# A change to a kernel

A Trainium2 kernel in Tile for eight cores. Each change is traced through the code before it is run; then its result is given, and at the end why.

## The inputs

From the reference program:

~~~python
D_MODEL = 2048
BATCH = 1
SEQ = 1024
DEPTH = 1
CHUNK = 64
D_MIX = D_MODEL
ATTN_WIDTH = D_MIX // 2
SSD_WIDTH = D_MIX - ATTN_WIDTH
ATTN_HEAD_DIM = 128
ATTN_Q_HEADS = ATTN_WIDTH // ATTN_HEAD_DIM
ATTN_KV_HEADS = 2
ROPE_THETA = 500000.0
ROPE_PARTIAL_DIV = 4
IDX_HEADS = 16
IDX_HEAD_DIM = 64
IDX_TOPK_MAX = 256
Q_BLOCK = 128
SSD_HEAD_DIM = 64
SSD_HEADS = SSD_WIDTH // SSD_HEAD_DIM
SSD_GROUPS = 4
SSD_HEADS_PER_GROUP = SSD_HEADS // SSD_GROUPS
SSD_STATE = 128
SSD_CONV = 4
SSD_CHUNK = CHUNK
SSD_XBC_WIDTH = SSD_WIDTH + 2 * SSD_GROUPS * SSD_STATE
DEEPNORM_ALPHA = (2.0 * DEPTH) ** 0.25
DEEPNORM_BETA = (8.0 * DEPTH) ** -0.25
LN_EPS = 1e-5
RMS_EPS = 1e-5
IN_WIDTHS = (
    ATTN_Q_HEADS * ATTN_HEAD_DIM,
    ATTN_KV_HEADS * ATTN_HEAD_DIM,
    ATTN_KV_HEADS * ATTN_HEAD_DIM,
    ATTN_WIDTH,
    IDX_HEADS * IDX_HEAD_DIM,
    IDX_HEAD_DIM,
    IDX_HEADS,
    SSD_WIDTH,
    SSD_XBC_WIDTH,
    SSD_HEADS,
)
IN_TOTAL = sum(IN_WIDTHS)
VALUE_COL = 2
def setup_float32(seed: int = 0) -> dict:
    key = jax.random.key(0)
    ks = jax.random.split(key, 12)
    x = jax.random.normal(ks[0], (BATCH, SEQ, D_MODEL), jnp.float32)
    blk_keys = jax.random.split(ks[1], len(IN_WIDTHS))
    blocks = []
    for j, w in enumerate(IN_WIDTHS):
        scale = D_MODEL ** -0.5 * (DEEPNORM_BETA if j == VALUE_COL else 1.0)
        blocks.append(jax.random.normal(blk_keys[j], (DEPTH, D_MODEL, w), jnp.float32) * scale)
    w_in = jnp.concatenate(blocks, axis=-1)
    w_out = jax.random.normal(ks[2], (DEPTH, D_MIX, D_MODEL), jnp.float32) * (D_MIX ** -0.5 * DEEPNORM_BETA)
    conv_w = jax.random.normal(ks[3], (DEPTH, SSD_CONV, SSD_XBC_WIDTH), jnp.float32) * SSD_CONV ** -0.5
    conv_b = 0.01 * jax.random.normal(ks[4], (DEPTH, SSD_XBC_WIDTH), jnp.float32)
    u = jax.random.uniform(ks[5], (DEPTH, SSD_HEADS), jnp.float32)
    dt0 = jnp.exp(u * (math.log(0.1) - math.log(0.001)) + math.log(0.001))
    dt_bias = dt0 + jnp.log(-jnp.expm1(-dt0))
    a_log = jnp.log(jax.random.uniform(ks[6], (DEPTH, SSD_HEADS), jnp.float32, 1.0, 16.0))
    d_skip = 1.0 + 0.1 * jax.random.normal(ks[7], (DEPTH, SSD_HEADS), jnp.float32)
    ssd_norm_w = 1.0 + 0.1 * jax.random.normal(ks[8], (DEPTH, SSD_WIDTH), jnp.float32)
    ln_g = 1.0 + 0.1 * jax.random.normal(ks[9], (DEPTH, D_MODEL), jnp.float32)
    ln_b = 0.01 * jax.random.normal(ks[10], (DEPTH, D_MODEL), jnp.float32)
    return {"x": x, "w_in": w_in, "w_out": w_out, "conv_w": conv_w, "conv_b": conv_b,
            "dt_bias": dt_bias, "a_log": a_log, "d_skip": d_skip, "ssd_norm_w": ssd_norm_w,
            "ln_g": ln_g, "ln_b": ln_b}
def setup_float32(seed=0):
    import zlib
    import numpy as np
    out = dict(_drawn_inputs(seed))
    spreads = {}
    factors = {'conv_b': 8.0, 'd_skip': 2.76, 'ln_b': 5.739}
    for name, (base, spread) in spreads.items():
        noise = np.random.default_rng([zlib.crc32(name.encode()), seed]).standard_normal(out[name].shape)
        drawn = base * np.exp(spread * noise) if base else spread * noise
        out[name] = __import__('jax').numpy.asarray(drawn.astype(out[name].dtype))
    for name, factor in factors.items():
        out[name] = (out[name] * factor).astype(out[name].dtype)
    return out
def setup_inputs():
    return {k: jnp.asarray(v).astype(jnp.bfloat16) for k, v in setup_float32(0).items()}
~~~

## The kernel

This version passes the check below.

~~~python
import numpy as np
import ml_dtypes
from concourse import bass, mybir
from concourse.kernels.custom_comms.operand import DstId, remote_transfer
from concourse.kernels.custom_comms.mesh import (
    tile_mesh_allgather_device,
    tile_mesh_alltoall_device,
)
from concourse.libnrt import (
    TRN2_NUM_CORES_PER_NODE,
    PhysicalAddress,
    get_dma_mask_from_physical,
    logical_to_physical_core_id,
)
F32 = mybir.dt.float32
BF16 = mybir.dt.bfloat16
FP16 = mybir.dt.float16
ACT = mybir.ActivationFunctionType
ALU = mybir.AluOpType
AX = mybir.AxisListType
GROUPS = [list(range(8))]
SHARD8 = ("core_a", "core_b", "hbm")
SEQ = 1024
D = 2048
KT = 16
THETA = 500000.0
TOPK = 256
N_BISECT = 18
NEG = -1.0e30
ALPHA = 2.0 ** 0.25
LN_EPS = 1e-5
RMS_EPS = 1e-5
C_Q, C_K, C_ZA, C_QI, C_KI, C_ZS, C_XBC, C_DT = 0, 1024, 1536, 2560, 3584, 3664, 4688, 6736
def input_shard_spec():
    return {
        "dt_bias": (None, SHARD8),
        "a_log": (None, SHARD8),
        "d_skip": (None, SHARD8),
    }
def _angles(dim):
    rot = dim // 4
    half = rot // 2
    inv = (np.float32(THETA) ** (-np.arange(half, dtype=np.float32) * np.float32(2.0) / np.float32(rot))).astype(np.float32)
    ang = np.arange(SEQ, dtype=np.float32)[:, None] * inv[None, :]
    return np.cos(ang).astype(np.float32), np.sin(ang).astype(np.float32)
def _constants():
    bf = ml_dtypes.bfloat16
    ck, sk = _angles(128)
    ci, si = _angles(64)
    row_tab = np.concatenate([ck, sk, ci, si], axis=1).astype(np.float32)
    tab_q = np.zeros((128, 2, SEQ), np.float32)
    tab_q[:, 0] = 1.0
    tab_q[0:16, 0], tab_q[16:32, 0] = ck.T, ck.T
    tab_q[0:16, 1], tab_q[16:32, 1] = -sk.T, sk.T
    tab_i = np.zeros((128, 2, SEQ), np.float32)
    tab_i[:, 0] = 1.0
    for o in (0, 64):
        tab_i[o:o + 8, 0], tab_i[o + 8:o + 16, 0] = ci.T, ci.T
        tab_i[o:o + 8, 1], tab_i[o + 8:o + 16, 1] = -si.T, si.T
    ident = np.eye(128)
    swap_q = np.zeros((128, 128))
    for m in range(32):
        swap_q[(m + 16) % 32, m] = 1.0
    swap_i = np.zeros((128, 128))
    for o in (0, 64):
        for m in range(16):
            swap_i[o + (m + 8) % 16, o + m] = 1.0
    k = np.arange(128)
    upper = (k[:, None] <= k[None, :]).astype(np.float32)
    after = (k[:, None] > k[None, :]).astype(np.float32)
    ones = np.ones((128, 128))
    mats = np.stack([ident, swap_q, swap_i, upper, after, ones], axis=1).astype(bf)
    chunk = np.arange(SEQ) // 64
    adm = np.where(chunk[None, :] <= chunk[:, None], 0.0, NEG).astype(bf)
    pow2 = np.broadcast_to(2.0 ** -np.arange(1, N_BISECT + 1), (128, N_BISECT)).astype(np.float32)
    return row_tab, tab_q.astype(np.float16), tab_i.astype(np.float16), mats, adm, np.ascontiguousarray(pow2)
def kernel(tc, ins, outs):
    nc = tc.nc
    out = outs[0]
    x, w_in, w_out = ins["x"], ins["w_in"], ins["w_out"]
    row_tab_np, tab_q_np, tab_i_np, mats_np, adm_np, pow2_np = _constants()
    row_tab_d = nc.inline_tensor(row_tab_np, name="c_row_tab")
    tab_q_d = nc.inline_tensor(tab_q_np, name="c_tab_q")
    tab_i_d = nc.inline_tensor(tab_i_np, name="c_tab_i")
    mats_d = nc.inline_tensor(mats_np, name="c_mats")
    adm_d = nc.inline_tensor(adm_np, name="c_adm")
    pow2_d = nc.inline_tensor(pow2_np, name="c_pow2")
    pid = nc.sync.partition_id()
    vpid = nc.vector.partition_id()
    row0 = pid * 128
    grp = (pid // 2) * 128
    with (
        tc.sbuf_pool(name="main", bufs=1) as sb,
        tc.psum_pool(name="wide", bufs=2) as pw,
        tc.psum_pool(name="narrow", bufs=4) as pn,
        nc.allow_non_contiguous_dma(reason="small parameter vectors"),
    ):
        def wide(dtype=F32, shape=(128, 1024)):
            return pw.tile(list(shape), dtype, tag="wide", name="wide")
        def nar(shape=(128, 512), dtype=F32):
            return pn.tile(list(shape), dtype, tag="nar", name="nar")
        def wcols(c0, n):
            return w_in[0, :, c0:c0 + n].rearrange("(t p) c -> p t c", p=128)
        xT = sb.tile([128, KT, SEQ], BF16, name="xT", tag="big", bufs=2)
        xo = sb.tile([128, KT, 128], BF16, name="xo", tag="xo")
        mats = sb.tile([128, 6, 128], BF16, name="mats")
        ident, swap_q, swap_i, upper, after, ones = (mats[:, i, :] for i in range(6))
        rtab = sb.tile([128, 48], F32, name="rtab")
        w_ms = sb.tile([128, KT, 96], BF16, name="w_ms", tag="w_ms")
        def load_x(b):
            nc.sync.dma_start_transpose(out=xT[:, :, b * 128:(b + 1) * 128], in_=x[0, b * 128:(b + 1) * 128, :])
        def wblock(col):
            wb = sb.tile([128, KT, 128], BF16, name="wb", tag="wb", bufs=4)
            nc.sync.dma_start(out=wb[:], in_=w_in[0, :, bass.ds(col, 128)].rearrange("(t p) c -> p t c", p=128))
            return wb
        def load_tab(src):
            t = sb.tile([128, 2, SEQ], FP16, name="tab", tag="tab")
            nc.sync.dma_start(out=t[:], in_=src[:])
            return t
        w_qi = wblock(C_QI + row0)
        for b in range(2):
            load_x(b)
        w_xs = wblock(C_XBC + row0)
        for b in range(2, 5):
            load_x(b)
        nc.sync.dma_start(out=w_ms[:, :, 0:80], in_=wcols(C_KI, 80))
        nc.sync.dma_start(out=w_ms[:, :, 80:96], in_=wcols(C_DT, 16))
        nc.sync.dma_start_transpose(out=xo[:], in_=x[0, bass.ds(row0, 128), :])
        nc.sync.dma_start(out=mats[:], in_=mats_d[:])
        nc.sync.dma_start(out=rtab[:], in_=row_tab_d[bass.ds(row0, 128), :])
        for b in range(5, 8):
            load_x(b)
        tab_i = load_tab(tab_i_d)
        def project(wb, cols=512):
            for h in range(2):
                ps = nar()
                n = 512 // cols
                for j in range(n):
                    for t in range(KT):
                        o = h * 512 + j * cols
                        nc.tensor.matmul(ps[:, j * cols:(j + 1) * cols], wb[:, t, :], xT[:, t, o:o + cols],
                                         start=t == 0 and j == 0, stop=t == KT - 1, skip_group_check=n > 1)
                yield slice(h * 512, (h + 1) * 512), ps
        def rope_half(sl, ps, tab, swap, dst, rows):
            raw = dst if rows < 128 else sb.tile([128, 512], BF16, name="raw", tag="raw", bufs=2)[:]
            nc.scalar.copy(raw, ps[:])
            t1 = sb.tile([128, 512], F32, name="rt1", tag="f2", bufs=2)
            t2 = sb.tile([128, 512], F32, name="rt2", tag="f2", bufs=2)
            nc.vector.tensor_mul(t2[0:rows], ps[0:rows, :], tab[0:rows, 0, sl])
            sw = nar()
            nc.tensor.matmul(sw[:], swap, raw, start=True, stop=True)
            nc.vector.tensor_mul(t1[0:rows], sw[0:rows], tab[0:rows, 1, sl])
            nc.vector.tensor_add(dst[0:rows], t1[0:rows], t2[0:rows])
        qi_s = sb.tile([128, 8, 128], BF16, name="qi_s", tag="qis")
        qi = sb.tile([128, 8, 128], BF16, name="qi", tag="qi")
        qi_f = qi_s[:].rearrange("p a b -> p (a b)")
        for sl, ps in project(w_qi, 256):
            rope_half(sl, ps, tab_i, swap_i, qi_f[:, sl], 128)
        def rope_rows(ps3, dst3, nh, half, cs, sn):
            shp = [128, nh, half]
            c_, s_ = cs.unsqueeze(1).to_broadcast(shp), sn.unsqueeze(1).to_broadcast(shp)
            x1, x2 = ps3[:, :, 0:half], ps3[:, :, half:2 * half]
            a = sb.tile([128, 4, nh, half], F32, name=f"rope{half}")
            nc.vector.tensor_mul(a[:, 0], x1, c_)
            nc.vector.tensor_mul(a[:, 1], x2, s_)
            nc.vector.tensor_mul(a[:, 2], x2, c_)
            nc.vector.tensor_mul(a[:, 3], x1, s_)
            nc.vector.tensor_sub(dst3[:, :, 0:half], a[:, 0], a[:, 1])
            nc.vector.tensor_add(dst3[:, :, half:2 * half], a[:, 2], a[:, 3])
        ms_ps = nar()
        for t in range(KT):
            nc.tensor.matmul(ms_ps[:, 0:96], xo[:, t, :], w_ms[:, t, :], start=t == 0, stop=t == KT - 1)
        ag1 = sb.tile([128, 160], BF16, name="ag1")
        ev1 = sb.tile([128, 8, 160], BF16, name="ev1")
        kr = sb.tile([128, 3, 128], BF16, name="kr")
        ki3 = ms_ps[:, 0:64].unsqueeze(1)
        kd3 = kr[:, 0, 0:64].unsqueeze(1)
        nc.scalar.copy(kd3[:, :, 16:64], ki3[:, :, 16:64])
        rope_rows(ki3, kd3, 1, 8, rtab[:, 32:40], rtab[:, 40:48])
        nc.vector.tensor_copy(kr[:, 0, 64:128], kr[:, 0, 0:64])
        nc.scalar.copy(ag1[:, 128:144], ms_ps[:, 80:96])
        nc.vector.tensor_sub(ag1[:, 144:160], ms_ps[:, 80:96], ag1[:, 128:144])
        widx = sb.tile([128, 16], F32, name="widx")
        nc.scalar.copy(widx[:], ms_ps[:, 64:80])
        kt_ps = nar((128, 1024), BF16)
        nc.tensor.transpose(kt_ps[:, 0:128], kr[:, 0, :], ident)
        nc.scalar.copy(ag1[:, 0:128], kt_ps[:, 0:128])
        tile_mesh_allgather_device(tc, ev1[:], ag1[:], "R p f -> S p R f", replica_groups=GROUPS)
        tile_mesh_alltoall_device(tc, qi[:], qi_s[:], replica_groups=GROUPS)
        wabs = sb.tile([128, 16], F32, name="wabs")
        nc.vector.scalar_tensor_tensor(wabs[:], widx[:], -1.0, widx[:], ALU.mult, ALU.max)
        wsgn = sb.tile([128, 16], F32, name="wsgn")
        nc.vector.tensor_scalar(wsgn[:], widx[:], 0.0, 2.0, ALU.is_ge, ALU.mult)
        nc.vector.tensor_scalar(wsgn[:], wsgn[:], 1.0, None, ALU.subtract)
        dsgn = sb.tile([128, 16, 128], BF16, name="dsgn", tag="t4", bufs=4)
        for h in range(16):
            nc.vector.tensor_scalar(dsgn[:, h, :], ident, wsgn[:, h:h + 1], None, ALU.mult)
        adm = sb.tile([128, SEQ], BF16, name="adm", tag="adm")
        nc.sync.dma_start(out=adm[:], in_=adm_d[bass.ds(row0, 128), :])
        pow2 = sb.tile([128, N_BISECT], F32, name="pow2")
        nc.sync.dma_start(out=pow2[:], in_=pow2_d[:])
        sc = wide()
        for c in range(8):
            prs = []
            for hh in range(2):
                for h in range(2):
                    p = nar()
                    sl = slice(hh * 64, hh * 64 + 64)
                    nc.tensor.matmul(p[:].rearrange("p (r s) -> p r s", r=4), qi[sl, c, :],
                                     ev1[sl, 4 * h:4 * h + 4, 0:128], start=True, stop=True)
                    prs.append(p)
            for j, p in enumerate(prs):
                hh, h = j // 2, j % 2
                head = 2 * c + hh
                r = sb.tile([128, 512], BF16, name="relu", tag="P", bufs=4)
                if (4 * c + j) % 5 < 3:
                    nc.scalar.activation(r[:], p[:], ACT.Relu, scale=wabs[:, head:head + 1])
                else:
                    nc.vector.tensor_scalar(r[:], p[:], 0.0, wabs[:, head:head + 1], ALU.max, ALU.mult)
                nc.tensor.matmul(sc[:, h * 512:(h + 1) * 512], dsgn[:, head, :], r[:], start=head == 0, stop=head == 15)
        scs = sb.tile([128, SEQ], F32, name="scs", tag="f4", bufs=3)
        st = sb.tile([128, 8], F32, name="st")
        hi, lo, rng, thr, cnt, d = (st[:, i:i + 1] for i in range(6))
        nc.vector.tensor_reduce(lo, sc[:], AX.X, ALU.min)
        nc.vector.tensor_reduce(hi, sc[:], AX.X, ALU.max)
        nc.vector.tensor_add(scs[:], sc[:], adm[:])
        nc.vector.tensor_sub(rng, hi, lo)
        wk = sb.tile([128, N_BISECT], F32, name="wk")
        nc.vector.tensor_scalar(wk[:], pow2[:], rng, None, ALU.mult)
        nc.vector.tensor_add(thr, lo, wk[:, 0:1])
        junk = sb.tile([128, SEQ], BF16, name="junk", tag="adm")
        for k in range(N_BISECT):
            nc.vector.tensor_scalar(junk[:], scs[:], thr, 0.0, ALU.is_ge, ALU.add, accum_out=cnt)
            nc.vector.tensor_scalar(d, cnt, float(TOPK) - 0.5, 0.5, ALU.is_ge, ALU.subtract)
            nc.vector.scalar_tensor_tensor(thr, d, wk[:, k:k + 1], thr, ALU.mult, ALU.add)
        nc.vector.scalar_tensor_tensor(thr, wk[:, N_BISECT - 1:N_BISECT], -0.5, thr, ALU.mult, ALU.add)
        mb = sb.tile([128, SEQ], BF16, name="mb", tag="w_ms")
        nc.vector.tensor_scalar(mb[:], scs[:], thr, NEG, ALU.is_lt, ALU.mult)
        cw = sb.tile([128, 3, 5], BF16, name="cw")
        for i, c0 in enumerate((row0, grp + 1024, grp + 1536)):
            nc.sync.dma_start(out=cw[:, i, 0:4], in_=ins["conv_w"][0, :, bass.ds(c0, 128)].rearrange("k c -> c k"))
            nc.sync.dma_start(out=cw[:, i, 4:5], in_=ins["conv_b"][0, bass.ds(c0, 128)].unsqueeze(1))
        hp = sb.tile([128, 4], BF16, name="hp")
        nc.sync.dma_start(out=hp[:, 0:2], in_=ins["dt_bias"][0:1, :].to_broadcast([128, 2]))
        nc.sync.dma_start(out=hp[:, 2:4], in_=ins["a_log"][0:1, :].to_broadcast([128, 2]))
        dsk = sb.tile([128, 1], BF16, name="dsk")
        for h in range(2):
            nc.sync.dma_start(out=dsk[h * 64:(h + 1) * 64, :], in_=ins["d_skip"][0:1, h:h + 1].to_broadcast([64, 1]))
        nw = sb.tile([128, 8], BF16, name="nw")
        nc.sync.dma_start(out=nw[:], in_=ins["ssd_norm_w"][0, :].rearrange("(c p) -> p c", p=128))
        def conv_block(i, wb):
            u = sb.tile([128, SEQ + 4], F32, name="u", tag="u", bufs=2)
            nc.vector.memset(u[:, 0:4], 0.0)
            y = sb.tile([128, SEQ], F32, name="y", tag="f4", bufs=3)
            o = sb.tile([128, SEQ], BF16, name=f"conv{i}")
            for sl, ps in project(wb, 256 if i == 0 else 512):
                a = sl.start
                nc.scalar.copy(u[:, 4 + a:516 + a], ps[:])
                nc.vector.tensor_scalar(y[:, sl], u[:, a + 1:a + 513], cw[:, i, 0:1], cw[:, i, 4:5], ALU.mult, ALU.add)
                for k in range(1, 4):
                    nc.vector.scalar_tensor_tensor(y[:, sl], u[:, a + 1 + k:a + 513 + k], cw[:, i, k:k + 1], y[:, sl], ALU.mult, ALU.add)
                nc.scalar.activation(o[:, sl], y[:, sl], ACT.Silu)
            return o
        xsT = conv_block(0, w_xs)
        BT = conv_block(1, wblock(C_XBC + 1024 + grp))
        CT = conv_block(2, wblock(C_XBC + 1536 + grp))
        zsT = sb.tile([128, SEQ], BF16, name="zsT")
        for sl, ps in project(wblock(C_ZS + row0)):
            nc.scalar.activation(zsT[:, sl], ps[:], ACT.Silu)
        qz_s = sb.tile([128, 8, 256], BF16, name="qz_s", tag="qs")
        qz = sb.tile([128, 8, 256], BF16, name="qz")
        for sl, ps in project(wblock(C_ZA + row0)):
            nc.scalar.activation(qz_s[:, sl.start // 128:sl.stop // 128, 128:256], ps[:].rearrange("p (s r) -> p s r", s=4), ACT.Silu)
        w_kv = sb.tile([128, KT, 512], BF16, name="w_kv", tag="w_kv")
        nc.sync.dma_start(out=w_kv[:], in_=wcols(C_K, 512))
        kv_ps = nar()
        for t in range(KT):
            nc.tensor.matmul(kv_ps[:], xo[:, t, :], w_kv[:, t, :], start=t == 0, stop=t == KT - 1)
        ag2 = sb.tile([128, 512], BF16, name="ag2")
        every = sb.tile([128, 8, 512], BF16, name="every")
        k3 = kv_ps[:, 0:256].rearrange("p (g d) -> p g d", g=2)
        nc.scalar.copy(kr[:, 1:3, 32:128], k3[:, :, 32:128])
        rope_rows(k3, kr[:, 1:3, :], 2, 16, rtab[:, 0:16], rtab[:, 16:32])
        nc.scalar.copy(ag2[:, 256:512], kv_ps[:, 256:512])
        kt2 = nar((128, 1024), BF16)
        for i in range(2):
            nc.tensor.transpose(kt2[:, i * 128:(i + 1) * 128], kr[:, 1 + i, :], ident)
        nc.scalar.copy(ag2[:, 0:256], kt2[:, 0:256])
        tile_mesh_allgather_device(tc, every[:], ag2[:], "R p f -> S p R f", replica_groups=GROUPS)
        tab_q = load_tab(tab_q_d)
        q_sb = sb.tile([128, SEQ], BF16, name="q_sb", tag="b2a", bufs=3)
        for sl, ps in project(wblock(C_Q + row0)):
            rope_half(sl, ps, tab_q, swap_q, q_sb[:, sl], 32)
            nc.vector.tensor_copy(qz_s[:, sl.start // 128:sl.stop // 128, 0:128], q_sb[:, sl].rearrange("p (s r) -> p s r", s=4))
        tile_mesh_alltoall_device(tc, qz[:], qz_s[:], replica_groups=GROUPS)
        sdt = sb.tile([128, 8, 2], F32, name="sdt")
        nc.vector.tensor_add(sdt[:], ev1[:, :, 128:144][:, :, bass.ds(vpid * 2, 2)],
                             ev1[:, :, 144:160][:, :, bass.ds(vpid * 2, 2)])
        def s16t(nm, dtype=F32):
            return sb.tile([128, 8, 2], dtype, name=nm)
        xb, en, lnv, dt, da = s16t("xb"), s16t("en"), s16t("lnv"), s16t("dt"), s16t("da")
        nc.vector.tensor_add(xb[:], sdt[:], hp[:, 0:2].unsqueeze(1).to_broadcast([128, 8, 2]))
        nc.vector.scalar_tensor_tensor(en[:], xb[:], -1.0, xb[:], ALU.mult, ALU.min)
        nc.scalar.activation(en[:], en[:], ACT.Exp)
        nc.scalar.activation(lnv[:], en[:], ACT.Ln, bias=1.0)
        nc.vector.scalar_tensor_tensor(dt[:], xb[:], 0.0, lnv[:], ALU.max, ALU.add)
        nega = sb.tile([128, 2], F32, name="nega")
        nc.scalar.activation(nega[:], hp[:, 2:4], ACT.Exp)
        nc.vector.tensor_scalar(nega[:], nega[:], -1.0, None, ALU.mult)
        nc.vector.tensor_mul(da[:], dt[:], nega[:].unsqueeze(1).to_broadcast([128, 8, 2]))
        dah, dal = s16t("dah", BF16), s16t("dal", BF16)
        nc.vector.tensor_copy(dah[:], da[:])
        nc.vector.tensor_sub(dal[:], da[:], dah[:])
        def t4(nm):
            return sb.tile([128, 16, 128], BF16, name=nm, tag="t4", bufs=4)
        rh, rl, L, E = t4("rh"), t4("rl"), t4("L"), t4("E")
        ub = upper.unsqueeze(1).to_broadcast([128, 16, 128])
        for dst, src in ((rh, dah), (rl, dal)):
            nc.gpsimd.tensor_mul(dst[:], ub, src[:].rearrange("p r h -> p (r h)").unsqueeze(2).to_broadcast([128, 16, 128]))
        cdec, decs = s16t("cdec"), s16t("decs")
        cdf, dcf = cdec[:].rearrange("p r h -> p (r h)"), decs[:].rearrange("p r h -> p (r h)")
        for mat, dst, last in ((after, L, dcf), (ones, E, cdf)):
            for j in range(4):
                p = nar()
                sl = slice(4 * j, 4 * j + 4)
                p3 = p[:].rearrange("p (a l) -> p a l", a=4)
                nc.tensor.matmul(p3, mat, rh[:, sl, :], start=True, stop=False)
                nc.tensor.matmul(p3, mat, rl[:, sl, :], start=False, stop=True)
                nc.scalar.activation(dst[:, sl, :], p3, ACT.Exp)
                nc.scalar.activation(last[:, sl], p3[:, :, 127:128].squeeze(2), ACT.Exp)
        xs_ps, b_ps = nar((128, 1024), BF16), nar((128, 1024), BF16)
        for r in range(8):
            sl = slice(r * 128, (r + 1) * 128)
            nc.tensor.transpose(xs_ps[:, sl], xsT[:, sl], ident)
            nc.tensor.transpose(b_ps[:, sl], BT[:, sl], ident)
        xdt = sb.tile([128, 16, 64], BF16, name="xdt", tag="qi")
        xdd = sb.tile([128, 16, 64], BF16, name="xdd")
        Br = sb.tile([128, 8, 128], BF16, name="Br", tag="qis2")
        bc16 = [128, 16, 64]
        nc.vector.tensor_mul(xdt[:], xs_ps[:].rearrange("p (a d) -> p a d", a=16),
                             dt[:].rearrange("p r h -> p (r h)").unsqueeze(2).to_broadcast(bc16))
        nc.vector.tensor_mul(xdd[:], xdt[:], dcf.unsqueeze(2).to_broadcast(bc16))
        nc.scalar.copy(Br[:].rearrange("p a b -> p (a b)"), b_ps[:])
        CE, M = t4("CE"), t4("M")
        CT4 = CT[:].rearrange("p (r l) -> p r l", r=8)
        for h in range(2):
            nc.vector.tensor_mul(CE[:].rearrange("p (r h) l -> p r h l", h=2)[:, :, h, :], CT4,
                                 E[:].rearrange("p (r h) l -> p r h l", h=2)[:, :, h, :])
        cb = wide()
        for r in range(8):
            sl = slice(r * 128, (r + 1) * 128)
            nc.tensor.matmul(cb[:, sl], BT[:, sl], CT[:, sl], start=r % 4 == 0, stop=True, skip_group_check=True)
        cbm = sb.tile([128, 8, 128], BF16, name="cbm", tag="b2a", bufs=3)
        nc.vector.tensor_mul(cbm[:], cb[:].rearrange("p (r l) -> p r l", r=8), upper.unsqueeze(1).to_broadcast([128, 8, 128]))
        for h in range(2):
            nc.vector.tensor_mul(M[:].rearrange("p (r h) l -> p r h l", h=2)[:, :, h, :], cbm[:],
                                 L[:].rearrange("p (r h) l -> p r h l", h=2)[:, :, h, :])
        sts = wide()
        for r in range(8):
            nc.tensor.matmul(sts[:, r * 128:(r + 1) * 128], Br[:, r, :], xdd[:, 2 * r:2 * r + 2, :].rearrange("p h d -> p (h d)"),
                             start=r % 4 == 0, stop=True, skip_group_check=True)
        hst = sb.tile([128, 8, 128], F32, name="hst", tag="f4", bufs=3)
        hb = sb.tile([128, 8, 128], BF16, name="hb", tag="b2a", bufs=3)
        nc.vector.tensor_copy(hst[:, 0, :], sts[:, 0:128])
        for r in range(1, 7):
            for h in range(2):
                sl = slice(h * 64, (h + 1) * 64)
                nc.vector.scalar_tensor_tensor(hst[:, r, sl], hst[:, r - 1, sl], cdec[:, r, h:h + 1],
                                               sts[:, r * 128 + h * 64:r * 128 + (h + 1) * 64], ALU.mult, ALU.add)
        nc.scalar.copy(hb[:, 0:7, :], hst[:, 0:7, :])
        yps = wide()
        for r in range(8):
            for h in range(2):
                o = yps[h * 64:(h + 1) * 64, r * 128:(r + 1) * 128]
                nc.tensor.matmul(o, xdt[:, 2 * r + h, :], M[:, 2 * r + h, :], start=r % 4 == 0, stop=r == 0, skip_group_check=True)
                if r:
                    nc.tensor.matmul(o, hb[:, r - 1, h * 64:(h + 1) * 64], CE[:, 2 * r + h, :], start=False, stop=True, skip_group_check=True)
        yt = sb.tile([128, SEQ], BF16, name="yt", tag="b2a", bufs=3)
        nc.vector.scalar_tensor_tensor(yt[:], xsT[:], dsk[:, 0:1], yps[:], ALU.mult, ALU.add)
        g_s = sb.tile([128, 8, 128], BF16, name="g_s", tag="qis")
        gg = sb.tile([128, 8, 128], BF16, name="gg")
        nc.vector.tensor_mul(g_s[:].rearrange("p a b -> p (a b)"), yt[:], zsT[:])
        tile_mesh_alltoall_device(tc, gg[:], g_s[:], replica_groups=GROUPS)
        gsq = sb.tile([128, 8, 128], BF16, name="gsq", tag="b2a", bufs=3)
        nc.vector.tensor_mul(gsq[:], gg[:], gg[:])
        rs_ps = nar()
        for c in range(8):
            nc.tensor.matmul(rs_ps[:, (c // 2) * 128:(c // 2 + 1) * 128], ones, gsq[:, c, :], start=c == 0, stop=c % 2 == 1,
                             skip_group_check=True)
        rs = sb.tile([128, 4, 128], F32, name="rs", tag="b2a", bufs=3)
        epst = sb.tile([128, 2], F32, name="epst")
        nc.vector.memset(epst[:, 0:1], RMS_EPS)
        nc.vector.memset(epst[:, 1:2], LN_EPS)
        rs2 = rs[:].rearrange("p a b -> p (a b)")
        nc.scalar.activation(rs2, rs_ps[:], ACT.Ln, bias=epst[:, 0:1], scale=1.0 / 256.0)
        nc.scalar.activation(rs2, rs2, ACT.Exp, scale=-0.5)
        mix = sb.tile([128, 16, 128], BF16, name="mix", tag="xo")
        for i in range(2):
            nc.vector.tensor_mul(mix[:, 8 + i:16:2, :], gg[:, i:8:2, :], rs[:])
        nc.vector.tensor_mul(mix[:, 8:16, :], mix[:, 8:16, :], nw[:].unsqueeze(2).to_broadcast([128, 8, 128]))
        wo = []
        for i in range(2):
            w = sb.tile([128, 8, D], BF16, name=f"wo{i}", tag="big", bufs=2)
            for j in range(2):
                nc.sync.dma_start(out=w[:, 4 * j:4 * j + 4, :],
                                  in_=w_out[0, (8 - 8 * i) * 128 + j * 512:(8 - 8 * i) * 128 + (j + 1) * 512, :].rearrange("(t p) c -> p t c", p=128))
            wo.append(w)
        xr = sb.tile([128, D], BF16, name="xr", tag="wb", bufs=4)
        nc.sync.dma_start(out=xr[:], in_=x[0, bass.ds(row0, 128), :])
        lng = sb.tile([128, D], BF16, name="lng", tag="wb", bufs=4)
        lnb = sb.tile([128, D], BF16, name="lnb", tag="wb", bufs=4)
        nc.sync.dma_start(out=lng[:], in_=ins["ln_g"][0:1, :].to_broadcast([128, D]))
        nc.sync.dma_start(out=lnb[:], in_=ins["ln_b"][0:1, :].to_broadcast([128, D]))
        hres = [sb.tile([128, 2, 512], F32, name=f"hres{i}", tag="u", bufs=2) for i in range(2)]
        for n in range(4):
            o = nar()
            for i in range(8):
                nc.tensor.matmul(o[:], mix[:, 8 + i, :], wo[0][:, i, n * 512:(n + 1) * 512], start=i == 0, stop=i == 7)
            nc.vector.scalar_tensor_tensor(hres[n // 2][:, n % 2, :], xr[:, n * 512:(n + 1) * 512], ALPHA, o[:], ALU.mult, ALU.add)
        sums = sb.tile([128, 8], F32, name="sums")
        rsum = sb.tile([128, 8], F32, name="rsum")
        nmax = sb.tile([128, 8], F32, name="nmax")
        pT = sb.tile([128, 8, 8, 128], BF16, name="pT", tag="w_kv")
        scale = 128.0 ** -0.5
        for g in range(2):
            for r in range(4):
                h = 4 * g + r
                S = wide()
                for half in range(2):
                    nc.tensor.matmul(S[:, half * 512:(half + 1) * 512].rearrange("p (r s) -> p r s", r=4), qz[:, h, 0:128],
                                     every[:, 4 * half:4 * half + 4, 128 * g:128 + 128 * g], start=True, stop=True)
                sm = sb.tile([128, SEQ], F32, name="sm", tag="f4", bufs=3)
                nc.vector.tensor_tensor_reduce(out=sm[:], in0=S[:], in1=mb[:], op0=ALU.add, op1=ALU.max, scale=scale,
                                               scalar=-3.0e38, accum_out=nmax[:, h:h + 1])
                nc.vector.tensor_scalar(nmax[:, h:h + 1], nmax[:, h:h + 1], -1.0, None, ALU.mult)
                P = sb.tile([128, SEQ], BF16, name="P", tag="P", bufs=4)
                nc.scalar.activation(P[:], sm[:], ACT.Exp, bias=nmax[:, h:h + 1], accum_out=sums[:, h:h + 1])
                nc.vector.reciprocal(rsum[:, h:h + 1], sums[:, h:h + 1])
                nc.vector.tensor_scalar(P[:], P[:], rsum[:, h:h + 1], None, ALU.mult)
                tp = nar((128, 1024), BF16)
                for b in range(8):
                    nc.tensor.transpose(tp[:, b * 128:(b + 1) * 128], P[:, b * 128:(b + 1) * 128], ident)
                tp3 = tp[:].rearrange("p (b q) -> p b q", b=8)
                if h % 2:
                    nc.vector.tensor_copy(pT[:, :, h, :], tp3)
                else:
                    nc.scalar.copy(pT[:, :, h, :], tp3)
            ov = nar()
            for b in range(8):
                nc.tensor.matmul(ov[:].rearrange("p (r q) -> p r q", r=4), every[:, b, 256 + 128 * g:384 + 128 * g],
                                 pT[:, b, 4 * g:4 * g + 4, :], start=b == 0, stop=b == 7)
            nc.vector.tensor_mul(mix[:, 4 * g:4 * g + 4, :], ov[:].rearrange("p (r q) -> p r q", r=4), qz[:, 4 * g:4 * g + 4, 128:256])
        bst = sb.tile([128, 4, 6], F32, name="bst")
        for n in range(4):
            o = nar()
            hn = hres[n // 2][:, n % 2, :]
            for i in range(8):
                nc.tensor.matmul(o[:], mix[:, i, :], wo[1][:, i, n * 512:(n + 1) * 512], start=i == 0, stop=i == 7)
            nc.vector.tensor_add(hn, hn, o[:])
            nc.vector.bn_stats(bst[:, n, :], hn)
        mv = sb.tile([128, 4], F32, name="mv")
        nc.vector.bn_aggr(mv[:, 0:2], bst[:].rearrange("p a b -> p (a b)"))
        nc.scalar.activation(mv[:, 2:3], mv[:, 1:2], ACT.Ln, bias=epst[:, 1:2])
        nc.scalar.activation(mv[:, 2:3], mv[:, 2:3], ACT.Exp, scale=-0.5)
        nc.vector.scalar_tensor_tensor(mv[:, 3:4], mv[:, 0:1], -1.0, mv[:, 2:3], ALU.mult, ALU.mult)
        res = sb.tile([128, D], BF16, name="res", tag="qs")
        for n in range(4):
            sl = slice(n * 512, (n + 1) * 512)
            t = sb.tile([128, 512], BF16, name="lnt", tag="raw", bufs=2)
            nc.scalar.activation(t[:], hres[n // 2][:, n % 2, :], ACT.Identity, bias=mv[:, 3:4], scale=mv[:, 2:3])
            nc.vector.tensor_mul(t[:], t[:], lng[:, sl])
            nc.vector.tensor_add(res[:, sl], t[:], lnb[:, sl])
        full = sb.tile([128, 2, 8, 1024], BF16, name="full", tag="big", bufs=2)
        for i in range(2):
            nc.sync.dma_start(out=out[0, 0:128, i * 1024:(i + 1) * 1024], in_=res[:, i * 1024:(i + 1) * 1024], cond=pid < 1)
        with tc.collective(replica_groups=GROUPS, shared_outs=[full[:]], sems=2, alternate_barrier_sems=True) as tcc:
            for arm in tc.SwitchCoreId([mybir.EngineType.Pool], n=2 * TRN2_NUM_CORES_PER_NODE):
                rank = arm.logical % 8
                root = arm.logical - rank
                phys = [logical_to_physical_core_id((root + r) % TRN2_NUM_CORES_PER_NODE, arm.node_id_4, trn_type="TRN2") for r in range(8)]
                assert phys[rank] == arm.pa.phys
                masks = [get_dma_mask_from_physical(phys[r], phys[0]) for r in range(8)]
                if rank:
                    to = PhysicalAddress.from_phys(phys[0])
                    for i in range(2):
                        tcc.remote_dma_fused([remote_transfer(
                            dst_ids=[DstId(rid=to.rid, pnc=to.pnc)], dma_engine_mask=masks[rank],
                            remote_sem=tcc.sems[i].sem, src=res[:, i * 1024:(i + 1) * 1024], dst=full[:, i, rank, :])])
                else:
                    tcc.wait_entry_barrier(synchronizes=[])
                    for i in range(2):
                        tcc.wait_inc(tcc.sems[i], sum(m.bit_count() for m in masks[1:]), acquire=[full[:, i, 1:8, :]])
        for i in range(2):
            nc.sync.dma_start(out=out[0, 128:1024, i * 1024:(i + 1) * 1024].rearrange("(r p) f -> p r f", p=128),
                              in_=full[:, i, 1:8, :], cond=pid < 1)
~~~

## The check

Each version is built for the chip and then run in the instruction-level simulator with its race detector on. The run must end, and the outputs must be finite and agree with the reference within bounds. A version can fail by a data race, a semaphore race, a deadlock, NaN or inf, wrong values, a read of memory that it has not written, or a refusal by the build. The simulator fills memory that was never written with NaN and refuses most reads of bytes that still belong to an earlier tile. Tile gives a tile its slot at its first write; tiles of one tag take their slots in the order in which the code first writes them, while other ready work may be reordered; a deadlock over slots is found when the kernel is built. The race detector takes semaphore waits and drains, with what follows from them, as order. Queue order serves between TensorE's matmuls and transposes, except in the row-tile case below; on another engine it does not order a compute instruction's write after an earlier compute instruction's read, whatever the distance. It also counts as data races, when nothing orders them, two engines on one PSUM bank and 32-partition quadrant, reads included; two matmuls from different row tiles of one tiling mode into one bank and quadrant; and two Pool instructions in which different Q7 cores both read or both write the same 16 partitions, the cores being counted from each operand's start partition. A wait on an engine's compute instruction covers its earlier compute instructions. Most reads of SBUF or PSUM bytes last written under another tensor's name are refused, padding included.

## Change 1, to the kernel above

~~~diff
--- before.py
+++ after.py
@@ -1,11 +1,8 @@
+from contextlib import ExitStack
 import numpy as np
 import ml_dtypes
 from concourse import bass, mybir
 from concourse.kernels.custom_comms.operand import DstId, remote_transfer
-from concourse.kernels.custom_comms.mesh import (
-    tile_mesh_allgather_device,
-    tile_mesh_alltoall_device,
-)
 from concourse.libnrt import (
     TRN2_NUM_CORES_PER_NODE,
     PhysicalAddress,
@@ -94,6 +91,7 @@
         tc.psum_pool(name="wide", bufs=2) as pw,
         tc.psum_pool(name="narrow", bufs=4) as pn,
         nc.allow_non_contiguous_dma(reason="small parameter vectors"),
+        ExitStack() as cc_stack,
     ):
         def wide(dtype=F32, shape=(128, 1024)):
             return pw.tile(list(shape), dtype, tag="wide", name="wide")
@@ -101,36 +99,67 @@
             return pn.tile(list(shape), dtype, tag="nar", name="nar")
         def wcols(c0, n):
             return w_in[0, :, c0:c0 + n].rearrange("(t p) c -> p t c", p=128)
+        def hold(inst, gate):
+            tc.add_manual_dep(inst.ins, gate.ins.name,
+                              mybir.DependencyInfo(mybir.DependencyClass.Sync, mybir.DependencyReason.DATA),
+                              reason="leave the DMA engines to the exchanges")
+        qi = sb.tile([128, 8, 128], BF16, name="qi", tag="qi")
+        ev1 = sb.tile([128, 8, 160], BF16, name="ev1")
+        every = sb.tile([128, 8, 512], BF16, name="every")
+        qz = sb.tile([128, 8, 256], BF16, name="qz")
+        gg = sb.tile([128, 8, 128], BF16, name="gg")
+        cc = cc_stack.enter_context(tc.collective(
+            replica_groups=GROUPS, shared_outs=[qi[:], ev1[:], every[:], qz[:], gg[:]], sems=5))
+        slots = iter(cc.sems)
+        def allgather(dst, src):
+            sem = next(slots)
+            cc.wait_inc(sem, cc.remote_dma_broadcast_einops(dst[:], src[:], remote_sem=sem, repeat="R p f -> S p R f"), acquire=[dst[:]])
+        def alltoall(dst, src):
+            sem = next(slots)
+            cc.wait_inc(sem, cc.remote_dma_broadcast_einops(dst[:], src[:], remote_sem=sem, rearrange="R P S F -> S P R F"), acquire=[dst[:]])
         xT = sb.tile([128, KT, SEQ], BF16, name="xT", tag="big", bufs=2)
         xo = sb.tile([128, KT, 128], BF16, name="xo", tag="xo")
         mats = sb.tile([128, 6, 128], BF16, name="mats")
-        ident, swap_q, swap_i, upper, after, ones = (mats[:, i, :] for i in range(6))
+        ident, swap_q, swap_i, upper, later, ones = (mats[:, i, :] for i in range(6))
         rtab = sb.tile([128, 48], F32, name="rtab")
         w_ms = sb.tile([128, KT, 96], BF16, name="w_ms", tag="w_ms")
         def load_x(b):
             nc.sync.dma_start_transpose(out=xT[:, :, b * 128:(b + 1) * 128], in_=x[0, b * 128:(b + 1) * 128, :])
-        def wblock(col):
+        def wblock(col, gate=None):
             wb = sb.tile([128, KT, 128], BF16, name="wb", tag="wb", bufs=4)
-            nc.sync.dma_start(out=wb[:], in_=w_in[0, :, bass.ds(col, 128)].rearrange("(t p) c -> p t c", p=128))
+            ld = nc.sync.dma_start(out=wb[:], in_=w_in[0, :, bass.ds(col, 128)].rearrange("(t p) c -> p t c", p=128))
+            if gate is not None:
+                hold(ld, gate)
             return wb
-        def load_tab(src):
-            t = sb.tile([128, 2, SEQ], FP16, name="tab", tag="tab")
-            nc.sync.dma_start(out=t[:], in_=src[:])
-            return t
         w_qi = wblock(C_QI + row0)
         for b in range(2):
             load_x(b)
         w_xs = wblock(C_XBC + row0)
-        for b in range(2, 5):
+        for b in range(2, 8):
             load_x(b)
+        nc.sync.dma_start(out=mats[:], in_=mats_d[:])
+        tab_i = sb.tile([128, 2, SEQ], FP16, name="tab_i", tag="tab")
+        nc.gpsimd.memset(tab_i[:, 0, :], 1.0)
+        nc.gpsimd.memset(tab_i[:, 1, :], 0.0)
+        for o in (0, 64):
+            nc.sync.dma_start(out=tab_i[o:o + 16], in_=tab_i_d[o:o + 16])
         nc.sync.dma_start(out=w_ms[:, :, 0:80], in_=wcols(C_KI, 80))
         nc.sync.dma_start(out=w_ms[:, :, 80:96], in_=wcols(C_DT, 16))
-        nc.sync.dma_start_transpose(out=xo[:], in_=x[0, bass.ds(row0, 128), :])
-        nc.sync.dma_start(out=mats[:], in_=mats_d[:])
         nc.sync.dma_start(out=rtab[:], in_=row_tab_d[bass.ds(row0, 128), :])
-        for b in range(5, 8):
-            load_x(b)
-        tab_i = load_tab(tab_i_d)
+        nc.vector.tensor_copy(xo[:], xT[:, :, bass.ds(vpid * 128, 128)])
+        w_B = wblock(C_XBC + 1024 + grp)
+        cw = sb.tile([128, 3, 5], BF16, name="cw")
+        for i, c0 in enumerate((row0, grp + 1024, grp + 1536)):
+            nc.sync.dma_start(out=cw[:, i, 0:4], in_=ins["conv_w"][0, :, bass.ds(c0, 128)].rearrange("k c -> c k"))
+            nc.sync.dma_start(out=cw[:, i, 4:5], in_=ins["conv_b"][0, bass.ds(c0, 128)].unsqueeze(1))
+        hp = sb.tile([128, 4], BF16, name="hp")
+        nc.sync.dma_start(out=hp[:, 0:2], in_=ins["dt_bias"][0:1, :].to_broadcast([128, 2]))
+        nc.sync.dma_start(out=hp[:, 2:4], in_=ins["a_log"][0:1, :].to_broadcast([128, 2]))
+        dsk = sb.tile([128, 1], BF16, name="dsk")
+        for h in range(2):
+            nc.sync.dma_start(out=dsk[h * 64:(h + 1) * 64, :], in_=ins["d_skip"][0:1, h:h + 1].to_broadcast([64, 1]))
+        nw = sb.tile([128, 8], BF16, name="nw")
+        nc.sync.dma_start(out=nw[:], in_=ins["ssd_norm_w"][0, :].rearrange("(c p) -> p c", p=128))
         def project(wb, cols=512):
             for h in range(2):
                 ps = nar()
@@ -152,10 +181,10 @@
             nc.vector.tensor_mul(t1[0:rows], sw[0:rows], tab[0:rows, 1, sl])
             nc.vector.tensor_add(dst[0:rows], t1[0:rows], t2[0:rows])
         qi_s = sb.tile([128, 8, 128], BF16, name="qi_s", tag="qis")
-        qi = sb.tile([128, 8, 128], BF16, name="qi", tag="qi")
         qi_f = qi_s[:].rearrange("p a b -> p (a b)")
         for sl, ps in project(w_qi, 256):
             rope_half(sl, ps, tab_i, swap_i, qi_f[:, sl], 128)
+        alltoall(qi, qi_s)
         def rope_rows(ps3, dst3, nh, half, cs, sn):
             shp = [128, nh, half]
             c_, s_ = cs.unsqueeze(1).to_broadcast(shp), sn.unsqueeze(1).to_broadcast(shp)
@@ -171,7 +200,6 @@
         for t in range(KT):
             nc.tensor.matmul(ms_ps[:, 0:96], xo[:, t, :], w_ms[:, t, :], start=t == 0, stop=t == KT - 1)
         ag1 = sb.tile([128, 160], BF16, name="ag1")
-        ev1 = sb.tile([128, 8, 160], BF16, name="ev1")
         kr = sb.tile([128, 3, 128], BF16, name="kr")
         ki3 = ms_ps[:, 0:64].unsqueeze(1)
         kd3 = kr[:, 0, 0:64].unsqueeze(1)
@@ -185,8 +213,7 @@
         kt_ps = nar((128, 1024), BF16)
         nc.tensor.transpose(kt_ps[:, 0:128], kr[:, 0, :], ident)
         nc.scalar.copy(ag1[:, 0:128], kt_ps[:, 0:128])
-        tile_mesh_allgather_device(tc, ev1[:], ag1[:], "R p f -> S p R f", replica_groups=GROUPS)
-        tile_mesh_alltoall_device(tc, qi[:], qi_s[:], replica_groups=GROUPS)
+        allgather(ev1, ag1)
         wabs = sb.tile([128, 16], F32, name="wabs")
         nc.vector.scalar_tensor_tensor(wabs[:], widx[:], -1.0, widx[:], ALU.mult, ALU.max)
         wsgn = sb.tile([128, 16], F32, name="wsgn")
@@ -196,19 +223,19 @@
         for h in range(16):
             nc.vector.tensor_scalar(dsgn[:, h, :], ident, wsgn[:, h:h + 1], None, ALU.mult)
         adm = sb.tile([128, SEQ], BF16, name="adm", tag="adm")
-        nc.sync.dma_start(out=adm[:], in_=adm_d[bass.ds(row0, 128), :])
         pow2 = sb.tile([128, N_BISECT], F32, name="pow2")
-        nc.sync.dma_start(out=pow2[:], in_=pow2_d[:])
         sc = wide()
+        gate = None
         for c in range(8):
             prs = []
             for hh in range(2):
                 for h in range(2):
                     p = nar()
                     sl = slice(hh * 64, hh * 64 + 64)
-                    nc.tensor.matmul(p[:].rearrange("p (r s) -> p r s", r=4), qi[sl, c, :],
+                    mm = nc.tensor.matmul(p[:].rearrange("p (r s) -> p r s", r=4), qi[sl, c, :],
                                      ev1[sl, 4 * h:4 * h + 4, 0:128], start=True, stop=True)
                     prs.append(p)
+                    gate = gate or mm
             for j, p in enumerate(prs):
                 hh, h = j // 2, j % 2
                 head = 2 * c + hh
@@ -218,6 +245,8 @@
                 else:
                     nc.vector.tensor_scalar(r[:], p[:], 0.0, wabs[:, head:head + 1], ALU.max, ALU.mult)
                 nc.tensor.matmul(sc[:, h * 512:(h + 1) * 512], dsgn[:, head, :], r[:], start=head == 0, stop=head == 15)
+        hold(nc.sync.dma_start(out=adm[:], in_=adm_d[bass.ds(row0, 128), :]), gate)
+        hold(nc.sync.dma_start(out=pow2[:], in_=pow2_d[:]), gate)
         scs = sb.tile([128, SEQ], F32, name="scs", tag="f4", bufs=3)
         st = sb.tile([128, 8], F32, name="st")
         hi, lo, rng, thr, cnt, d = (st[:, i:i + 1] for i in range(6))
@@ -236,18 +265,6 @@
         nc.vector.scalar_tensor_tensor(thr, wk[:, N_BISECT - 1:N_BISECT], -0.5, thr, ALU.mult, ALU.add)
         mb = sb.tile([128, SEQ], BF16, name="mb", tag="w_ms")
         nc.vector.tensor_scalar(mb[:], scs[:], thr, NEG, ALU.is_lt, ALU.mult)
-        cw = sb.tile([128, 3, 5], BF16, name="cw")
-        for i, c0 in enumerate((row0, grp + 1024, grp + 1536)):
-            nc.sync.dma_start(out=cw[:, i, 0:4], in_=ins["conv_w"][0, :, bass.ds(c0, 128)].rearrange("k c -> c k"))
-            nc.sync.dma_start(out=cw[:, i, 4:5], in_=ins["conv_b"][0, bass.ds(c0, 128)].unsqueeze(1))
-        hp = sb.tile([128, 4], BF16, name="hp")
-        nc.sync.dma_start(out=hp[:, 0:2], in_=ins["dt_bias"][0:1, :].to_broadcast([128, 2]))
-        nc.sync.dma_start(out=hp[:, 2:4], in_=ins["a_log"][0:1, :].to_broadcast([128, 2]))
-        dsk = sb.tile([128, 1], BF16, name="dsk")
-        for h in range(2):
-            nc.sync.dma_start(out=dsk[h * 64:(h + 1) * 64, :], in_=ins["d_skip"][0:1, h:h + 1].to_broadcast([64, 1]))
-        nw = sb.tile([128, 8], BF16, name="nw")
-        nc.sync.dma_start(out=nw[:], in_=ins["ssd_norm_w"][0, :].rearrange("(c p) -> p c", p=128))
         def conv_block(i, wb):
             u = sb.tile([128, SEQ + 4], F32, name="u", tag="u", bufs=2)
             nc.vector.memset(u[:, 0:4], 0.0)
@@ -262,22 +279,20 @@
                 nc.scalar.activation(o[:, sl], y[:, sl], ACT.Silu)
             return o
         xsT = conv_block(0, w_xs)
-        BT = conv_block(1, wblock(C_XBC + 1024 + grp))
-        CT = conv_block(2, wblock(C_XBC + 1536 + grp))
+        BT = conv_block(1, w_B)
+        CT = conv_block(2, wblock(C_XBC + 1536 + grp, gate))
         zsT = sb.tile([128, SEQ], BF16, name="zsT")
-        for sl, ps in project(wblock(C_ZS + row0)):
+        for sl, ps in project(wblock(C_ZS + row0, gate)):
             nc.scalar.activation(zsT[:, sl], ps[:], ACT.Silu)
         qz_s = sb.tile([128, 8, 256], BF16, name="qz_s", tag="qs")
-        qz = sb.tile([128, 8, 256], BF16, name="qz")
-        for sl, ps in project(wblock(C_ZA + row0)):
+        for sl, ps in project(wblock(C_ZA + row0, gate)):
             nc.scalar.activation(qz_s[:, sl.start // 128:sl.stop // 128, 128:256], ps[:].rearrange("p (s r) -> p s r", s=4), ACT.Silu)
         w_kv = sb.tile([128, KT, 512], BF16, name="w_kv", tag="w_kv")
-        nc.sync.dma_start(out=w_kv[:], in_=wcols(C_K, 512))
+        hold(nc.sync.dma_start(out=w_kv[:], in_=wcols(C_K, 512)), gate)
         kv_ps = nar()
         for t in range(KT):
             nc.tensor.matmul(kv_ps[:], xo[:, t, :], w_kv[:, t, :], start=t == 0, stop=t == KT - 1)
         ag2 = sb.tile([128, 512], BF16, name="ag2")
-        every = sb.tile([128, 8, 512], BF16, name="every")
         k3 = kv_ps[:, 0:256].rearrange("p (g d) -> p g d", g=2)
         nc.scalar.copy(kr[:, 1:3, 32:128], k3[:, :, 32:128])
         rope_rows(k3, kr[:, 1:3, :], 2, 16, rtab[:, 0:16], rtab[:, 16:32])
@@ -286,13 +301,14 @@
         for i in range(2):
             nc.tensor.transpose(kt2[:, i * 128:(i + 1) * 128], kr[:, 1 + i, :], ident)
         nc.scalar.copy(ag2[:, 0:256], kt2[:, 0:256])
-        tile_mesh_allgather_device(tc, every[:], ag2[:], "R p f -> S p R f", replica_groups=GROUPS)
-        tab_q = load_tab(tab_q_d)
+        allgather(every, ag2)
+        tab_q = sb.tile([32, 2, SEQ], FP16, name="tab_q", tag="tab")
+        nc.sync.dma_start(out=tab_q[:], in_=tab_q_d[0:32])
         q_sb = sb.tile([128, SEQ], BF16, name="q_sb", tag="b2a", bufs=3)
-        for sl, ps in project(wblock(C_Q + row0)):
+        for sl, ps in project(wblock(C_Q + row0, gate)):
             rope_half(sl, ps, tab_q, swap_q, q_sb[:, sl], 32)
             nc.vector.tensor_copy(qz_s[:, sl.start // 128:sl.stop // 128, 0:128], q_sb[:, sl].rearrange("p (s r) -> p s r", s=4))
-        tile_mesh_alltoall_device(tc, qz[:], qz_s[:], replica_groups=GROUPS)
+        alltoall(qz, qz_s)
         sdt = sb.tile([128, 8, 2], F32, name="sdt")
         nc.vector.tensor_add(sdt[:], ev1[:, :, 128:144][:, :, bass.ds(vpid * 2, 2)],
                              ev1[:, :, 144:160][:, :, bass.ds(vpid * 2, 2)])
@@ -319,7 +335,7 @@
             nc.gpsimd.tensor_mul(dst[:], ub, src[:].rearrange("p r h -> p (r h)").unsqueeze(2).to_broadcast([128, 16, 128]))
         cdec, decs = s16t("cdec"), s16t("decs")
         cdf, dcf = cdec[:].rearrange("p r h -> p (r h)"), decs[:].rearrange("p r h -> p (r h)")
-        for mat, dst, last in ((after, L, dcf), (ones, E, cdf)):
+        for mat, dst, last in ((later, L, dcf), (ones, E, cdf)):
             for j in range(4):
                 p = nar()
                 sl = slice(4 * j, 4 * j + 4)
@@ -378,9 +394,8 @@
         yt = sb.tile([128, SEQ], BF16, name="yt", tag="b2a", bufs=3)
         nc.vector.scalar_tensor_tensor(yt[:], xsT[:], dsk[:, 0:1], yps[:], ALU.mult, ALU.add)
         g_s = sb.tile([128, 8, 128], BF16, name="g_s", tag="qis")
-        gg = sb.tile([128, 8, 128], BF16, name="gg")
         nc.vector.tensor_mul(g_s[:].rearrange("p a b -> p (a b)"), yt[:], zsT[:])
-        tile_mesh_alltoall_device(tc, gg[:], g_s[:], replica_groups=GROUPS)
+        alltoall(gg, g_s)
         gsq = sb.tile([128, 8, 128], BF16, name="gsq", tag="b2a", bufs=3)
         nc.vector.tensor_mul(gsq[:], gg[:], gg[:])
         rs_ps = nar()
@@ -402,8 +417,9 @@
         for i in range(2):
             w = sb.tile([128, 8, D], BF16, name=f"wo{i}", tag="big", bufs=2)
             for j in range(2):
-                nc.sync.dma_start(out=w[:, 4 * j:4 * j + 4, :],
-                                  in_=w_out[0, (8 - 8 * i) * 128 + j * 512:(8 - 8 * i) * 128 + (j + 1) * 512, :].rearrange("(t p) c -> p t c", p=128))
+                hold(nc.sync.dma_start(
+                    out=w[:, 4 * j:4 * j + 4, :],
+                    in_=w_out[0, (8 - 8 * i) * 128 + j * 512:(8 - 8 * i) * 128 + (j + 1) * 512, :].rearrange("(t p) c -> p t c", p=128)), gate)
             wo.append(w)
         xr = sb.tile([128, D], BF16, name="xr", tag="wb", bufs=4)
         nc.sync.dma_start(out=xr[:], in_=x[0, bass.ds(row0, 128), :])
@@ -470,6 +486,7 @@
             nc.scalar.activation(t[:], hres[n // 2][:, n % 2, :], ACT.Identity, bias=mv[:, 3:4], scale=mv[:, 2:3])
             nc.vector.tensor_mul(t[:], t[:], lng[:, sl])
             nc.vector.tensor_add(res[:, sl], t[:], lnb[:, sl])
+        cc_stack.close()
         full = sb.tile([128, 2, 8, 1024], BF16, name="full", tag="big", bufs=2)
         for i in range(2):
             nc.sync.dma_start(out=out[0, 0:128, i * 1024:(i + 1) * 1024], in_=res[:, i * 1024:(i + 1) * 1024], cond=pid < 1)
~~~

### Trace

1. The hunks, in the diff's order.
   - Imports: `ExitStack` added, the two mesh helpers removed. `cc_stack` joins the `with`.
   - `hold` adds a manual dependency. `qi`, `ev1`, `every`, `qz`, `gg` move to the top (same shapes, same tags). One collective opens over them with `sems=5`; `allgather` and `alltoall` take one semaphore each.
   - `after` becomes `later`. `wblock` gets a `gate`. `load_tab` is removed.
   - All eight `load_x` come early. `tab_i` is built from two Pool memsets and two DMAs of 16 partitions. `xo` becomes a VectorE copy from `xT`.
   - `w_B`, `cw`, `hp`, `dsk`, `nw` load earlier.
   - `alltoall(qi, qi_s)` now precedes `allgather(ev1, ag1)`.
   - `gate` is the first score matmul; `adm`, `pow2`, the later weight blocks, `w_kv` and the `wo` loads are held on it.
   - `tab_q` becomes `[32, 2, SEQ]`. The last three exchanges use the new helpers. `cc_stack.close()` stands before `full`.

2. Names. `later` replaces `after` in the unpacking and in `((later, L, dcf), (ones, E, cdf))`; the matrix at index 4 is unchanged. `load_tab` had two callers, both replaced. `conv_block(1, w_B)` uses a tile written earlier from `C_XBC + 1024 + grp`, the same column as before. `gate = None` precedes `gate = gate or mm`, and every gated call follows the loop. No stale name is left.

3. `tab_i`. Does partial loading leave unwritten or wrong bytes? The memsets write `tab_i[:, 0, :]` with 1.0 and `tab_i[:, 1, :]` with 0.0 over all 128 partitions. The DMAs replace partitions 0..15 and 64..79. In `_constants`, `tab_i[:, 0] = 1.0` and zeros elsewhere, with changes at `o..o+15` for o = 0 and 64 only. The result equals the old table. Memset and DMA overlap in the same tile, so Tile's write-after-write tracking puts a semaphore between them. Both memsets are FP16 into SBUF, start at partition 0 and write disjoint columns; each Q7 core serves the same 16 partitions in both, so no two cores meet. Closed.

4. `tab_q`. The slot has 128 partitions but only 32 are written. `rope_half(..., 32)` reads `tab[0:rows, 0, sl]` and `tab[0:rows, 1, sl]` with rows = 32. The swap matmul reads `raw = dst`, all 128 rows of `q_sb`, which `nc.scalar.copy(raw, ps[:])` wrote. Nothing reads `tab` beyond partition 31. The slot's previous tile `tab_i` has its last read in the second `qi` rope half, long before. Closed.

5. `xo`. Old: the transpose of `x[0, row0:row0+128, :]` into `[128, 16, 128]`. New: `xT[:, :, bass.ds(vpid * 128, 128)]`. `load_x(b)` fills columns b*128..b*128+127 by the same transposing DMA, so core 0 takes block 0, core 3 columns 384..511, core 7 columns 896..1023: inside 1024, same values. The copy is BF16 SBUF to SBUF on VectorE with the partition range whole; the register offset is along the free dimension, the form `ev1[...][:, :, bass.ds(vpid * 2, 2)]` already has. All eight loads are traced ahead of it, so a read of any block is ordered after its writer. `xo` is read by `ms_ps` and `kv_ps` after this copy; the next tile of tag `xo`, `mix`, comes much later. Closed.

6. Slots of `wb`, bufs=4. First writes: w_qi (0), w_xs (1), w_B (2), CT block (3), ZS, ZA, Q, xr, lng, lnb. Old order was the same sequence. The fifth, ZS, takes the slot of w_qi, whose reads end with the `qi` projection, before the gate. ZA needs w_xs, read by `conv_block(0)`, which needs no gated load: its `cw` is now loaded early. Q needs w_B, likewise. No slot of an ungated tile waits for a held one that precedes the gate.

7. Does the gate close a cycle? The gate matmul reads `qi[sl, 0, :]` and `ev1`. `qi` needs w_qi, `xT`, `tab_i`, `mats`; `ev1` needs `xo`, `w_ms`, `rtab`, `mats`. All of these are ungated. `adm` is written only after the loop and read by `nc.vector.tensor_add(scs[:], sc[:], adm[:])`; `junk`, next on its tag, follows. `wo0` takes the second `big` slot and `wo1` the slot of `xT`; both loads are held on an earlier matmul, and `full` takes the slot of `wo0`. The arguments `inst.ins, gate.ins.name` are taken as waiter and awaited; the helper's reason text, "leave the DMA engines to the exchanges", fits only that direction, as the held loads must come after. No cycle follows from it.

8. Semaphores. `slots` hands out sems[0] qi, [1] ev1, [2] every, [3] qz, [4] gg: five calls, five semaphores, `next` never exhausted. Each counts one exchange, so increments of one exchange cannot meet the wait of another, even if a fast peer sends `ev1` while this core still waits for `qi`. The wait value is what the send call returns. All eight cores run the same order, so each send is eventually matched.

9. Rearrangement. Allgather keeps `"R p f -> S p R f"`: `ev1` [128, 8, 160] from `ag1` [128, 160], `every` [128, 8, 512] from `ag2` [128, 512]. Alltoall uses `rearrange="R P S F -> S P R F"`: source [128, 8, F] on each rank, block S going to rank S at index R. For `qi` F = 128, `qz` 256, `gg` 128, each matching its source. The helper's body is not printed, so it cannot be compared, but the pattern is the alltoall that the consumers need: `qi[sl, c, :]` holds the heads of core c for this core's rows.

10. Remote writes landing early. A peer may send `qz` before this core reaches its wait. Is the destination free? `every`, `qz`, `gg`, `ev1` own their tags and are declared at entry, before any other use. `qi` shares tag `qi` with `xdt` only. Each of the seven peer blocks of `qi` is covered by `acquire=[dst[:]]`, and the score matmuls precede `xdt`, which waits for those readers. No remote write to `qi` comes later.

11. Does the open collective hold the slot of `qi` until `cc_stack.close()`? If leaving the context counted as an access of the shared outputs, `xdt` would wait for an exit that follows the `gg` exchange, which itself needs `xdt`: a deadlock at build. The printed lines show an entry naming `shared_outs` and a per-exchange `acquire` that hands the bytes back. No printed line makes the close touch them; the body of the context is left out.

12. Sources. `g_s` reuses the slot of `qi_s`, and `res` that of `qz_s`. The sends are traced instructions with `src[:]` as operand, so the release of `qi_s` depends on them as on any accessor. How the local completion is taken is not printed. Between `qi_s` and `g_s` lie three further exchanges.

13. Crossbar transposes. The Trainium skill (debugging hangs) warns of transposes in flight with remote writes sent or received. This core's sends follow its eight transposes by data: the `qi` projection reads all of `xT`. A peer's `qi` could reach a slower core still transposing; the entry barrier no longer helps there. That is a chip hazard needing a closed cycle in which some core sends while it transposes. Its own sends come after its transposes, so the data writes close no such cycle. Entry semaphore writes remain, with the sends inside the builder; Tile serializes transposes against remote sends.

14. Space. No tile is enlarged; `qi`, `ev1`, `every`, `qz`, `gg` existed with the same sizes, and `tab_q` fits a slot sized by `tab_i`.

15. Forecast. No fault follows from the printed lines. The riskiest new access is `xdt` over `qi` while the collective stays open; `acquire=[dst[:]]` together with the score matmuls' reads closes it, unless the unseen exit touches `shared_outs`. After that ranks the source reuse of step 12. A pass is expected.

Verdict before the run: it passes the check (chance of passing: 69 in 100).

### Result

The version failed with a data race.

~~~text
   bass_rust.RaceCondition: Serialization hazard on a cycle of cores: each core sends the next a remote DMA, all can be in flight at once, and on each core one crossbar transpose can be in flight together with the DMA that arrives and the one it sends.
   core 0 > core 1: I-113 (complete once core 1's semaphore $255 >= 12); core 1's transpose I-131 (complete once core 1's semaphore $112 >= 32)
   core 1 > core 0: I-113 (complete once core 0's semaphore $255 >= 12); core 0's transpose I-131 (complete once core 0's semaphore $112 >= 32)
~~~

## Trying a fix

The message pairs remote operation I-113, sent from core 0 to core 1 and back, with transpose I-131 on each receiver. I-113 completes at the receiver's $255 >= 12, I-131 at its $112 >= 32. I-113 is numbered before I-131, and the first exchange needs `qi_s`, computed from all eight transposes. So I-113 is likely an entry signal of the collective that change 1 opens above `load_x`; step 13 left these signals to Tile's serialization. A transpose that follows its core's own send can start while that send and the peer's signal are unfinished, since the receiver's semaphore counts the arrival. A repair must issue entry signals after the local transposes. Opening just before `alltoall(qi, qi_s)` does so and keeps one collective and five semaphores. No other transposing DMA is printed.

~~~diff
--- before.py
+++ after.py
@@ -109,7 +109,4 @@
         qz = sb.tile([128, 8, 256], BF16, name="qz")
         gg = sb.tile([128, 8, 128], BF16, name="gg")
-        cc = cc_stack.enter_context(tc.collective(
-            replica_groups=GROUPS, shared_outs=[qi[:], ev1[:], every[:], qz[:], gg[:]], sems=5))
-        slots = iter(cc.sems)
         def allgather(dst, src):
             sem = next(slots)
@@ -185,4 +182,7 @@
         for sl, ps in project(w_qi, 256):
             rope_half(sl, ps, tab_i, swap_i, qi_f[:, sl], 128)
+        cc = cc_stack.enter_context(tc.collective(
+            replica_groups=GROUPS, shared_outs=[qi[:], ev1[:], every[:], qz[:], gg[:]], sems=5))
+        slots = iter(cc.sems)
         alltoall(qi, qi_s)
         def rope_rows(ps3, dst3, nh, half, cs, sn):
~~~

All eight transposes are now traced before the entry, so Tile's serialization makes the signals wait for them, as it did for the passing kernel's first mesh exchange. A core then sends nothing while it transposes, which breaks the cycle. Names, counts and slots stay: the helpers look up `cc` and `slots` only when called. The remaining risks are a hidden fault in reusing `qi_s` or `qi` within the open collective, and whether the unprinted entry waits for transposes; both seem moderate. Chance of passing: 77 in 100.

The patched version passed the check.

The pass confirms that moving the opening below the transposes removes the reported cycle. That Tile holds the signals back is a guess at left-out lines. "A repair must issue entry signals after the local transposes" is too strong: making the transposes wait until the signals have landed would break it too. The patch cures the fault, giving up the early opening; right after the last `load_x` loop would be another place. The patch was not run on a chip.

## Why change 1 failed

The rule that decides is the cycle of cores in the Trainium skill (debugging hangs), which counts a remote semaphore update as a remote write. Before the change, the mesh helpers were traced after every `load_x` and the `xo` transpose. Change 1 opens the collective above the eight transposes, so on every core an entry signal sent and one that arrives can be in flight together with a transpose.

A chip may be exposed: the page describes a hard DMA hang, measured with remote DMAs between SBUFs, and its condition, a working model, also counts writes that only raise a semaphore.

The trace in hindsight. Step 13 went wrong. It found the right hazard and then closed it: "Its own sends come after its transposes, so the data writes close no such cycle." That holds for the `qi` data but not for the entry signals. Those were dismissed with "Tile serializes transposes against remote sends", which assumed that serialization covers a signal's arrival at the peer, whatever the tracing order. Step 15's "No fault follows from the printed lines" falls with it.

The diff showed the opening above `load_x`, the final collective's `wait_entry_barrier` showed that entry signals exist, and the cited page counts writes that only raise a semaphore.

Step 11's open question about closing is answered in part: the patched version also closes after `res`, and passes.

To carry over. When a collective's opening moves ahead of crossbar transposes, treat its entry signals as remote writes and check that they cannot close a cycle in which each core has a transpose in flight together with a signal that arrives and one it sends. Sending the signals only after the core's own transposes are complete breaks it, and so does holding the transposes until the signals have landed; order by data on the later exchanges does not cover the signals.
